# A change to a kernel

A Trainium2 kernel in raw Bass. Each change is traced through the code before it is run; then its result is given, and at the end why.

## The inputs

From the reference program:

~~~python
D_MODEL = 1024
BATCH = 1
SEQ = 512
DEPTH = 2
GRID_W = 64
CTX_LEN = 256
ROPE_BASE = 10000.0
Q_BLOCK = 128
EPS = 1e-6
MLA_HEADS = D_MODEL // 128
MLA_NOPE = 64
MLA_ROPE = 32
MLA_QK = MLA_NOPE + MLA_ROPE
MLA_V = 64
Q_LORA = 3 * D_MODEL // 8
KV_LORA = D_MODEL // 4
MLA_IN = Q_LORA + KV_LORA + MLA_ROPE
CONV_CH = D_MODEL // 2
CONV_K = 31
EVEN_IN = MLA_IN + 2 * CONV_CH
EVEN_OUT = MLA_HEADS * MLA_V + CONV_CH
RW_N = 64
RW_HEADS = D_MODEL // 128
RW_DIM = RW_HEADS * RW_N
DECAY_LORA = 64
ICLR_LORA = 64
GATE_LORA = 128
SHIFT_K = 3
RW_IN = 3 * RW_DIM + 2 * DECAY_LORA + 2 * ICLR_LORA + GATE_LORA
GN_EPS = 64e-5
NA_HEADS = D_MODEL // 128
NA_DIM = 64
WIN_H = 8
WIN_W = 16
NA_IN = 3 * NA_HEADS * NA_DIM
ODD_IN = RW_IN + NA_IN
ODD_OUT = RW_DIM + NA_HEADS * NA_DIM
N_EXPERTS = 16
D_EXPERT = D_MODEL
EC_FACTOR = 2
N_HEADS = 16
HEAD_DIM = D_MODEL // N_HEADS
HD = N_HEADS * HEAD_DIM
ROT_DIM = HEAD_DIM // 4
ROPE_THETA = 500000.0
N_KV_GROUPS = 2
CMP_LEN = 32
def setup_inputs(seed=0):
    out = dict(first_inputs(seed))
    for name, value in second_inputs(seed + 1).items():
        if name != "x":
            out[name + "_2"] = value
    return out
def setup_inputs(seed=0):
    import zlib
    import numpy as np
    out = dict(_drawn_inputs(seed))
    spreads = {}
    factors = {'norm1_g': 3.21,
     'mla_q_norm': 8.0,
     'mla_kv_norm': 7.194,
     'mla_q_g': 8.0,
     'mla_k_g': 8.0,
     'cv_dw_b': 5.405,
     'cv_ln_g': 4.174,
     'cv_ln_b': 8.0,
     'rw_w2': 4.635,
     'rw_k_k': 4.117,
     'rw_k_a': 3.308,
     'rw_r_k': 2.944,
     'rw_gn_g': 5.622,
     'rw_gn_b': 8.0,
     'na_q_g': 8.0,
     'na_k_g': 8.0,
     'na_rpb': 6.93,
     'a_norm_2': 4.938,
     'a_b_f_2': 2.942,
     'a_q_gain_2': 8.0,
     'a_k_gain_2': 7.623,
     'kv_norm_2': 8.0,
     'kc_pe_2': 8.0,
     'vc_pe_2': 63.198,
     'kc_gain_2': 8.0,
     'ks_gain_2': 8.0,
     'kw_gain_2': 8.0,
     'b_norm_2': 8.0,
     'b_b_gate_2': 49.39,
     'b_q_gain_2': 8.0,
     'f_norm_2': 2.744,
     'f_conv_b_2': 5.716}
    for name, (base, spread) in spreads.items():
        noise = np.random.default_rng([zlib.crc32(name.encode()), seed]).standard_normal(out[name].shape)
        drawn = base * np.exp(spread * noise) if base else spread * noise
        out[name] = __import__('jax').numpy.asarray(drawn.astype(out[name].dtype))
    for name, factor in factors.items():
        out[name] = (out[name] * factor).astype(out[name].dtype)
    return out
~~~

## The kernel

This version passes the check below. Parts that the changes do not touch are left out, as marked.

~~~python
from contextlib import ExitStack
import concourse.bass as bass
import numpy as np
from concourse import mybir
F32 = mybir.dt.float32
F32R = mybir.dt.float32r
I32 = mybir.dt.int32
ALU = mybir.AluOpType
ACT = mybir.ActivationFunctionType
AX_X = mybir.AxisListType.X
P = 128
D = 1024
KD = D // P
SEQ = 512
CTX = 256
LT = SEQ // P
CT = CTX // P
NT = LT + CT
TOK = SEQ + CTX
EPS = 1e-6
# ... lines 21 to 24 left out
    turn = 0
    LOW, HALF = 100, 66
    def __init__(self, nc):
        self.nc = nc
    def __enter__(self):
        self.ctx = ExitStack()
# ... lines 31 to 34 left out
    def sb(self, name, shape, dt=F32):
        return self.ctx.enter_context(self.nc.sbuf_tensor(f"{name}_{Stage.turn}", shape, dt))
    def ps(self, name, shape, dt=F32):
        return self.ctx.enter_context(self.nc.psum_tensor(f"{name}_{Stage.turn}", shape, dt))
    def sem(self, name):
        s = self.nc.alloc_semaphore(f"{name}_{Stage.turn}", num=self.next)
        self.next += 1
        self.sems.append(s)
        return s
    def block(self):
        self.ctx.enter_context(ExitStack())
        return self.ctx.enter_context(self.nc.Block(no_gpsimd_drain=True))
# ... lines 47 to 51 left out
    def __init__(self, eng, sem):
        self.eng, self.sem, self.n = eng, sem, 0
# ... lines 54 to 57 left out
def load_all(nc, pairs, ahead=(), ahead_landed=None, mod=None):
# ... lines 59 to 72 left out
def modulation(nc, cT, sc, ada_w, ada_b, modT, gates, mod_dram, ident, first=(), rest=()):
    W, HK, NL, NP = 512, KD // 2, 4, 3
# ... lines 75 to 81 left out
        land = st.sb("ada_landing", [P, NL, HK, W])
        wh, wl = (st.sb(f"ada_{n}", [P, NP, HK, W], F32R) for n in ("hi", "lo"))
        mod = st.sb("mod", [2, 6 * D])
        bias = st.sb("ada_bias", [2, 6 * D])
# ... lines 86 to 187 left out
class Ahead:
    def __init__(self, nc, ctx, sc, ident, w, b, rows, first, count, low, sums=None):
        self.nc, self.sc, self.ident, self.rows = nc, sc, ident, rows
        self.wv, self.b = w.rearrange("(k p) n -> p k n", p=P), b
        self.first, self.count = first, count
        self.ring = ctx.enter_context(nc.sbuf_tensor(f"ada_ring_{first}", [P, 2, KD, AHEAD_W], F32))
        self.sums = ctx.enter_context(nc.sbuf_tensor(f"ada_rows_{first}", [2, count, AHEAD_W], F32))[:, :, :] \
            if sums is None else sums
        names = ["landed0", "landed1", "bias_landed", "summed", "kept", "stored"]
        sems = [nc.alloc_semaphore(f"ada_{n}_{first}", num=low + i) for i, n in enumerate(names)]
        self.landed, (self.bias_landed, self.summed, self.kept, self.stored) = sems[:2], sems[2:]
# ... lines 199 to 233 left out
def norm_turn(nc, x, width, outT, segments, ident, keep=None, lowT=None):
    K = width // P
    tiles = [t for s in segments for t in range(s[0], s[0] + s[1])]
    n = len(tiles)
    t0 = tiles[0]
    with Stage(nc) as st:
        junk = st.sb("squares", [P, width])
        xn = keep if keep is not None else st.sb("normed", [P, n, width])
        ss = st.sb("sum_squares", [P, n])
        rms = st.sb("mean_square", [P, n])
        rt = st.sb("root", [P, n])
        rs = st.sb("inverse_root", [P, n])
        ps = [st.ps(f"turn_ps{i}", [P, 512]) for i in range(4)]
        squared = st.sem("squared")
        mean_ready = st.sem("mean_ready")
        root_ready = st.sem("root_ready")
# ... lines 250 to 260 left out
        def _(act):
            for i, t in enumerate(tiles):
                if i:
                    act.wait_ge(squared, i)
                nc.scalar.activation(junk[:, :], x[:, t, 0:width], ACT.Square, accum_out=ss[:, i:i + 1]) \
                    .then_inc(squared, 1)
            act.wait_ge(mean_ready, 1)
            nc.scalar.activation(rt[:, :], rms[:, :], ACT.Sqrt).then_inc(root_ready, 1)
            if lowT is not None:
                u = 0
                for first, count, gain, shift in segments:
                    for k in range(K):
# ... lines 273 to 276 left out
                        else:
                            ins = nc.scalar.activation(to, src, ACT.Identity, scale=gain[:, k:k + 1],
                                                       bias=shift[:, k:k + 1])
# ... lines 280 to 282 left out
        def _(dve):
            dve.wait_ge(squared, n)
            nc.vector.tensor_scalar(rms[:, :], ss[:, :], 1.0 / width, EPS, ALU.mult, ALU.add).then_inc(mean_ready, 1)
            dve.wait_ge(root_ready, 1)
            nc.vector.reciprocal(rs[:, :], rt[:, :]).then_inc(inv_ready, 1)
# ... lines 288 to 316 left out
        def _(pool):
            for u, (first, count, gain, shift, k) in enumerate(units if shifted else ()):
                pool.wait_ge(kept, u + 1)
                nc.gpsimd.tensor_scalar(lowT[:, k, first * P:(first + count) * P], part[:, u % 4, 0:count * P],
                                        shift[:, k:k + 1], None, ALU.add).then_inc(low_ready, 1)
        @block.tensor
        def _(pe):
            u = 0
            for first, count, gain, shift in segments:
                pe.wait_ge(normed, first - t0 + count)
                for k in range(K):
                    if u >= 4:
                        pe.wait_ge(kept, u - 3)
                    for j in range(count):
                        mm = nc.tensor.transpose(ps[u % 4][:, j * P:(j + 1) * P],
# ... lines 332 to 338 stand in the diff
    pieces = [(job, a, min(a + PW, job[2])) for job in jobs for a in range(0, job[2], PW)]
    whole_tiles = sorted({t for job in jobs for t in job[3]}) if whole is not None else []
    def units(piece):
        job, a, b = piece
        if job[0] == "tok":
            return [(t,) for t in job[3]]
        return [(f, r) for f in range(a // P, b // P) for r in job[3]]
    before = [sum(len(units(p)) for p in pieces[:c]) for c in range(len(pieces) + 1)]
    with Stage(nc) as st:
        land = st.sb("w_landing", [P, RING, K, PW])
        wh, wl = (st.sb(f"w_{n}", [P, RING, K, PW], F32R) for n in ("hi", "lo"))
        ps = [st.ps(f"lin_ps{i}", [P, 512]) for i in range(NB)]
        landed = [st.sem(f"w_landed{i}") for i in range(RING)]
        low_landed = [st.sem(f"low_landed{k}") for k in range(K if low_from is not None else 0)]
        beside_done = st.sem("beside_done")
# ... lines 354 to 362 left out
        def _(sp):
            for c, (job, a, b) in enumerate(pieces):
                if c >= RING:
                    sp.wait_ge(split, c - RING + 1)
                sp.dma_start(land[:, c % RING, :, 0:b - a], wv[:, :, job[1] + a:job[1] + b]).then_inc(landed[c % RING], 16)
# ... lines 368 to 370 left out
        def _(pool):
            for k in range(len(low_landed)):
                pool.dma_start(hl[:, k, :], low_from[:, k, :]).then_inc(low_landed[k], 16)
            for dst, src in beside:
                pool.dma_start(dst, src).then_inc(beside_done, 16)
            if beside:
                pool.wait_ge(beside_done, 16 * len(beside))
# ... lines 378 to 409 left out
        def _(act):
            def hi_part(c):
                if c < len(pieces):
                    _, a, b = pieces[c]
                    act.wait_ge(landed[c % RING], 16 * (c // RING + 1))
                    if c >= RING:
                        act.wait_ge(summed, before[c - RING + 1])
# ... lines 417 to 425 left out
        def _(dve):
            chain = Chain(dve, chained)
            def lo_part(c):
                if c < len(pieces):
                    _, a, b = pieces[c]
                    dve.wait_ge(hi_ready, c + 1)
                    nc.vector.tensor_tensor(wl[:, c % RING, :, 0:b - a], land[:, c % RING, :, 0:b - a],
                                            wh[:, c % RING, :, 0:b - a].bitcast(F32), ALU.subtract).then_inc(split, 1)
            lo_part(0)
            for i, t in enumerate(whole_tiles):
                cols = slice(t * P, (t + 1) * P)
                dve.wait_ge(rows_hi, i + 1)
                nc.vector.tensor_tensor(hl[:, :, cols], whole[:, :, cols], hh[:, :, cols].bitcast(F32), ALU.subtract) \
                    .then_inc(rows_split, 1)
            for c in range(1, RING):
                lo_part(c)
            u = 0
            for c, piece in enumerate(pieces):
                job, a, b = piece
                for unit in units(piece):
                    dve.wait_ge(summed, u + 1)
                    if job[0] == "tok":
                        ins = job[4](ps[u % NB][:, 0:b - a], chain, *unit, a, b)
                    else:
                        ins = job[4](ps[u % NB][:, 0:unit[1][1] - unit[1][0]], chain, *unit)
# ... lines 451 to 456 stand in the diff
    chunks = [(job, g) for job in jobs for g in range(2)]
    with Stage(nc) as st:
        land = st.sb("w_landing", [P, NL, HK, 512])
        wh, wl = (st.sb(f"w_{n}", [P, NP, HK, 512], F32R) for n in ("hi", "lo"))
        ps = [[st.ps(f"lin_ps{i}_{t}", [P, 512]) for t in range(B)] for i in range(2)]
        landed = [st.sem(f"w_landed{i}") for i in range(NL)]
# ... lines 463 to 469 left out
        rows = [sum(len(j[2]) for j in jobs[:n]) for n in range(len(jobs) + 1)]
        @block.sync
        def _(sp):
            for c, ((c0, width, _, _), g) in enumerate(chunks):
                if c >= NL:
                    sp.wait_ge(split, c - NL + 1)
                sp.dma_start(land[:, c % NL, :, 0:width], wv[g][:, :, c0:c0 + width]).then_inc(landed[c % NL], 16)
        @block.tensor
        def _(pe):
            for c, ((c0, width, tiles, _), g) in enumerate(chunks):
                n = c // 2
                pe.wait_ge(split, c + 1)
                if n >= 2 and g == 0:
                    pe.wait_ge(kept, rows[n - 1])
# ... lines 484 to 494 left out
        def _(act):
            for c, ((c0, width, _, _), g) in enumerate(chunks):
                act.wait_ge(landed[c % NL], 16 * (c // NL + 1))
# ... lines 498 to 502 left out
        def _(dve):
# ... lines 504 to 509 left out
            def keep_rows(n):
                c0, width, tiles, keep = jobs[n]
                for i, t in enumerate(tiles):
                    if i < len(tiles) - 1:
                        dve.wait_ge(summed, rows[n] - n + i + 1)
                    else:
                        dve.wait_ge(used, 2 * n + 2)
                    keep(ps[n % 2][i][:, 0:width], chain, t).then_inc(kept, 1)
# ... lines 518 to 523 left out
def head_norm(nc, z, tiles, heads, dim, gain, pre=None, rope=None, scale=1.0, mod=None, pieces=()):
    n = len(tiles)
    with Stage(nc) as st:
        sq = st.sb("squares", [P, n, heads, dim])
        ss = st.sb("sum_squares", [P, n, heads])
        rt = st.sb("root", [P, n, heads])
        assembled = st.sem("assembled")
        squared = st.sem("squared")
        mean_ready = st.sem("mean_ready")
        root_ready = st.sem("root_ready")
# ... lines 534 to 555 left out
        def _(act):
            if pre:
                act.wait_ge(assembled, 1)
            for i, t in enumerate(tiles):
                nc.scalar.activation(sq[:, i], z[:, t], ACT.Square).then_inc(squared, 1)
            act.wait_ge(mean_ready, 1)
# ... lines 562 to 565 left out
        def _(dve):
# ... lines 567 to 584 left out
            if rope:
                rtiles, c0, halves, w, cos, sin = rope
                W = halves * 2 * w
# ... lines 588 to 606 left out
def turn(nc, jobs, ident, split=False, rows=None, beside=()):
# ... lines 608 to 695 left out
def attention(nc, units, ident, scale, dv=64, beside=()):
# ... lines 697 to 710 left out
        scored = st.sem("scored")
# ... lines 712 to 824 left out
def glu_padded(nc, a, gate, hp, pad):
    with Stage(nc) as st:
# ... lines 827 to 830 left out
        def _(act):
            nc.scalar.activation(gate, gate, ACT.Sigmoid).then_inc(sig, 1)
# ... lines 833 to 840 left out
def depthwise_steps(nc, hp, w, bias, acc):
    CK, CC = w.shape[2], hp.shape[1]
# ... lines 843 to 856 left out
def layer_norm_rows(nc, x, tiles, width):
    n = len(tiles)
    with Stage(nc) as st:
        stats = st.sb("stats", [P, n, 6])
        mv = st.sb("mean_var", [P, n, 2])
        rt = st.sb("root", [P, n])
        var_ready = st.sem("var_ready")
        root_ready = st.sem("root_ready")
# ... lines 865 to 867 left out
        def _(act):
            act.wait_ge(var_ready, 1)
            nc.scalar.activation(rt[:, :], rt[:, :], ACT.Sqrt).then_inc(root_ready, 1)
        @block.vector
        def _(dve):
            chain = Chain(dve, chained)
            for i, t in enumerate(tiles):
                last = nc.vector.bn_stats(stats[:, i, :], x[:, t, 0:width])
            chain(last)
            for i in range(n):
                last = nc.vector.bn_aggr(mv[:, i, :], stats[:, i, :])
            chain(last)
            nc.vector.tensor_scalar(rt[:, :], mv[:, :, 1], EPS, None, ALU.add).then_inc(var_ready, 1)
            dve.wait_ge(root_ready, 1)
# ... lines 882 to 885 left out
def silu_turn(nc, x, tiles, width, outT, gain, bias, ident):
    K = width // P
    groups = [tiles[i:i + 4] for i in range(0, len(tiles), 4)]
    with Stage(nc) as st:
# ... lines 890 to 893 left out
        jobs = [(k, g) for g in groups for k in range(K)]
# ... lines 895 to 903 left out
        def _(act):
            for u, (k, g) in enumerate(jobs):
                act.wait_ge(turned, u + 1)
                nc.scalar.activation(outT[:, k, g[0] * P:(g[-1] + 1) * P], ps[u % 4][:, 0:len(g) * P], ACT.Silu,
                                     bias=bias[:, k:k + 1], scale=gain[:, k:k + 1]).then_inc(kept, 1)
N_EXP = 16
def expert_rows(nt):
    LR = 2 * SEQ // N_EXP
    CR = 2 * CTX // N_EXP if nt > LT else 0
    return LR, CR, [(0, LT, 0, LR)] + ([(LT, CT, LR, LR + CR)] if CR else [])
def modulated_gains(nc, g, modT, part, gm, plus=0.0):
    with Stage(nc) as st:
        block = st.block()
        @block.vector
        def _(dve):
# ... lines 919 to 924 stand in the diff
    LR, CR, seqs = expert_rows(nt)
    R = LR + CR
    RT = R if CR else P
    rows_of = [0] * LT + [1] * (nt - LT)
    NROW = 2 if CR else 1
    E = N_EXP
    HK, QK, NL, NP = KD // 2, KD // 4, 4, 3
    order = [(w, 0, q) for w in (w1, w3) for q in range(4)]
    for e in range(1, E):
        order += [(w1, e, q) for q in range(4)] + [(w3, e, q) for q in range(4)] + [(w2, e - 1, q) for q in range(4)]
    order += [(w2, E - 1, q) for q in range(4)]
    G1, GE = 8, 12
# ... lines 937 to 954 stand in the diff
        left = st.sb("left", [E, nt * P])
        topv = st.sb("top_values", [E, R])
        top8 = st.sb("top_index", [E, R], mybir.dt.uint32)
# ... lines 958 to 960 left out
        nT = st.sb("normedT", [P, KD, nt * P])
        with nc.sbuf_tensor(f"normed_rows_{i}", [P, nt, D], F32) as h:
            pass
        wl = [st.sb(f"w_lo{c}", [P, QK, D], F32R) for c in range(NP)]
        p1 = st.ps("gate_ps", [P, D])
        p3 = st.ps("up_ps", [P, D])
        py = st.ps("down_ps", [P, D])
# ... lines 968 to 977 stand in the diff
        a_turned, top_ready, top_turned = st.sem("affinity_turned"), st.sem("top_ready"), st.sem("top_turned")
        idx_ready = st.sem("tokens_ready")
        chained = st.sem("chained")
# ... lines 981 to 999 left out
        def _(sp):
            def load(g):
                w, e, q = order[g]
                if g >= NL:
                    sp.wait_ge(split, g - NL + 1)
# ... lines 1005 to 1014 stand in the diff
            for t in range(nt):
                sp.wait_ge(h_ready, t + 1)
                sp.dma_start(tile_rows(t, h_dram), h[:, t, :]).then_inc(h_stored, 16)
            for row, (t0, n, r0, r1) in enumerate(seqs):
                sp.dma_start(g2r[r0:r1, :], mod_dram[row, 5 * D:6 * D].partition_broadcast(r1 - r0)) \
                    .then_inc(g2_landed, 16)
            for t in range(nt):
                sp.dma_start(tile_rows(t, sum_dram), x[:, t, :]).then_inc(x_stored, 16)
            for g in range(NL, len(order)):
                load(g)
            sp.wait_ge(y_added, 16 * E)
            for t in range(nt):
                sp.dma_start(x[:, t, :], tile_rows(t, sum_dram)).then_inc(x_back, 16)
            sp.wait_ge(x_back, 16 * nt)
        @block.gpsimd
        def _(pool):
# ... lines 1031 to 1035 left out
            pool.wait_ge(h_stored, 16 * nt)
            gather(0)
            gather(1)
            pool.wait_ge(x_stored, 16 * nt)
# ... lines 1040 to 1046 left out
                nc.gpsimd.indirect_dma_start(out=sum_dram,
                                             out_offset=bass.IndirectOffsetOnAxis(ap=idx[:, e:e + 1], axis=0),
                                             in_=ys[e % 2], in_offset=None, compute_op=ALU.add).then_inc(y_added, 16)
# ... lines 1050 to 1055 stand in the diff
                    pe.wait_ge(n_kept, 2 * (t - 1))
                for k in range(KD):
# ... lines 1058 to 1070 stand in the diff
            mm.then_inc(a_turned, 1)
            pe.wait_ge(top_ready, 1)
            nc.tensor.transpose(misc[1][0:R, 0:E], topv[:, :], ident[0:E, 0:E])
            nc.tensor.transpose(misc[1][0:R, E:2 * E], topi[:, :], ident[0:E, 0:E]).then_inc(top_turned, 1)
            def turn_rows(e):
                pe.wait_ge(gathered[e % 2], 16 * (e // 2 + 1))
                for half in range(2):
                    for kk in range(HK):
                        k = half * HK + kk
                        mm = nc.tensor.transpose(misc[half][:, kk * R:(kk + 1) * R], rows[e % 2][:, k * P:(k + 1) * P],
                                                 ident[0:R, 0:R])
                    mm.then_inc(rows_turned, 1)
            def quarter(out, v, g):
                pe.wait_ge(split, g + 1)
                q, c = order[g][2], g % NP
                for kk in range(QK):
                    k = q * QK + kk
                    first, last = k == 0, k == KD - 1
                    for n in range(2):
                        cols = slice(n * 512, (n + 1) * 512)
                        nc.tensor.matmul(out[0:R, cols], v[0][:, k, :], wh[c][:, kk, cols], start=first, stop=False,
                                         skip_group_check=True)
                        nc.tensor.matmul(out[0:R, cols], v[0][:, k, :], wl[c][:, kk, cols], start=False, stop=False,
                                         skip_group_check=True)
# ... lines 1095 to 1132 left out
        def _(act):
            def hi_part(g):
                if g >= len(order):
                    return
                act.wait_ge(landed[g % NL], 16 * (g // NL + 1))
                if g >= NP:
                    act.wait_ge(used, g - NP + 1)
                nc.scalar.activation(wh[g % NP][:, :, :], land[g % NL][:, :, :], ACT.Copy).then_inc(hi_ready, 1)
# ... lines 1141 to 1145 left out
                                         ACT.Copy).then_inc(done, 1)
            def silu(e):
                act.wait_ge(used, (4 if e == 0 else G1 + (e - 1) * GE + 4))
# ... lines 1149 to 1166 stand in the diff
                hi_part(g)
            turned_hi(misc, R, xs[0], 0, rows_turned, xs_hi)
            for g in range(NP, G1):
# ... lines 1170 to 1188 left out
        def _(dve):
# ... lines 1190 to 1204 left out
            def hidden(e, used_up):
                dve.wait_ge(silu_ready, e + 1)
                dve.wait_ge(used, used_up)
                tt(hid[0:R, :], p3[0:R, :], hid[0:R, :], ALU.mult).then_inc(hid_ready, 1)
            def rows_out(e, used_up):
                dve.wait_ge(used, used_up)
                if e >= 2:
# ... lines 1212 to 1229 stand in the diff
            dve.wait_ge(scored, 1)
            chain(nc.vector.tensor_reduce(m[:, :], pl, AX_X, ALU.max))
            tt(ex[:, :, :], pl, m[:, :].unsqueeze(2).broadcast_to(wide), ALU.subtract).then_inc(ready, 1)
            dve.wait_ge(expd, 1)
            chain(nc.vector.tensor_reduce(s[:, :], ex[:, :, :], AX_X, ALU.add))
            chain(nc.vector.reciprocal(s[:, :], s[:, :]))
# ... lines 1236 to 1252 left out
            dve.wait_ge(h_stored, 16 * nt)
# ... lines 1254 to 1263 left out
            for f in range(E - 1):
# ... lines 1265 to 1270 left out
                hidden(f + 1, g0 + 8)
# ... lines 1272 to 1277 left out
                rows_out(f, g0 + GE)
            turned_lo(misc, RT, hT[0], hT[1], E - 1, hid_hi, hid_kept)
            lo_part(G1 + GE * (E - 1) + 3)
# ... lines 1281 to 1287 stand in the diff
        def sb(name, shape, c=ctx):
            return c.enter_context(nc.sbuf_tensor(name, shape, F32))
        with nc.sbuf_tensor("h1T_low_0", [P, KD, TOK], F32R) as hl:
            pass
        catT = sb("mixedT", [P, KD, TOK])
        with ExitStack() as c1:
            gm = sb("gm1_0", [P, 2, KD], c1)
            U = sb("mla_in", [P, NT, QL + KVL + RD], c1)
            modulated_gains(nc, d["norm1_g"][:, 0, :], modT, 1, gm)
            tiles = list(range(NT))
            M = QL + KVL + RD
            with ExitStack() as c2:
                A = sb("conv_a", [P, 4, TOK], c2)
                G = sb("conv_gate", [P, 4, TOK], c2)
                with nc.sbuf_tensor("h1T_0", [P, KD, TOK], F32R) as hT:
# ... lines 1303 to 1309 left out
                           [("tok", 0, M, tiles, keepU),
                            ("feat", M, CONV, [(0, SEQ), (SEQ, TOK)], keepF(A)),
                            ("feat", M + CONV, CONV, [(0, SEQ), (SEQ, TOK)], keepF(G))])
# ... lines 1313 to 1316 left out
            V = sb("kv_0", [P, NT, H8, 128], c1)
            Z = sb("qk_0", [P, NT, H8, DQ], c1)
# ... lines 1319 to 1340 left out
            def assemble(chain):
                last = nc.vector.tensor_copy(Z[:, :, :, 0:64].rearrange("p t h d -> p (t h) d"),
                                             V[:, :, :, 0:64].rearrange("p t h d -> p (t h) d"))
                for t in tiles:
                    last = nc.vector.tensor_copy(Z[:, t, :, 64:DQ], U[:, t, QL + KVL:].unsqueeze(1)
# ... lines 1346 to 1351 left out
            for h in range(H8):
                for t in range(NT):
                    lo, hi = (0, NT) if t < LT else (LT, NT)
# ... lines 1355 to 1358 left out
                    units.append((mms, n, [V[:, j, h, 64:128] for j in range(lo, hi)], O[:, t, h * 64:(h + 1) * 64]))
            acc = U[:, :, :].rearrange("p t m -> p (t m)")[:, 0:4 * TOK].rearrange("p (c t) -> p c t", c=4)
            attention(nc, units, ident, DQ ** -0.5, beside=depthwise_steps(nc, hp, cst["cv_w"], cst["cv_b"], acc))
            cr = vr[:, :, 0:CONV]
            turn(nc, [([acc[:, c, t * P:(t + 1) * P] for c in range(4)], cr[:, t, :], None) for t in tiles], ident)
            layer_norm_rows(nc, cr, tiles, CONV)
# ... lines 1365 to 1372 stand in the diff
            nc.sbuf_tensor(f"mixedT_lo_{Stage.turn}", [P, K, n], F32R) as hl:
        turns = [0]
        def keep(ps, chain, t, a, b):
            to = x[:, t, a:b]
            i = turns[0] % 2
# ... lines 1378 to 1384 stand in the diff
    linear_split(nc, hh, hl, w, [(c, 512, tiles, keep(c)) for c in (0, 512)], RING=2)
def store_rows(nc, x, out, n):
    with Stage(nc) as st:
# ... lines 1388 to 1394 left out
NCHUNK = TOK // RC
LEVELS = 7
RW = 512
DECAY = float(np.exp(-0.5))
def wkv_direction(nc, back, LW, CC, AD, U, kk, V, Y, S, em, etm, mid, spare, spare2, cst):
# ... lines 1400 to 1413 left out
    LC = LV - 1
    with Stage(nc) as st:
# ... lines 1416 to 1428 left out
        Z0, MT, QB, QK = ([buf(f"{n}{g}") for g in range(2)] for n in ("XT", "MT", "QBT", "QKT"))
        Z = (Z0, [spared(5 + g) for g in range(2)])
# ... lines 1431 to 1818 left out
        keepm = st.sb("keep", [P, 4 * TOK])
# ... lines 1820 to 1871 left out
def head_unit_keys(nc, U, kk, T, cst, mod):
    with Stage(nc) as st:
# ... lines 1874 to 1879 left out
        root = st.sem("root_ready")
# ... lines 1881 to 1891 left out
        def _(dve):
# ... lines 1893 to 1900 left out
            dve.wait_ge(root, 1)
# ... lines 1902 to 1914 left out
        def _(act):
# ... lines 1916 to 1918 left out
            nc.scalar.activation(inv[:, :, :], inv[:, :, :], ACT.Sqrt).then_inc(root, 1)
            mod.scalar(act, pieces, mod_ps)
GN_EPS = 64e-5
def group_norm_gate(nc, Y, T, d, gn_g, gn_b, catT, ident, mod):
    with Stage(nc) as st:
# ... lines 1924 to 1931 left out
        root = st.sem("root_ready")
# ... lines 1933 to 1945 left out
        def _(act):
            act.wait_ge(var, 1)
            nc.scalar.activation(va[:, :], va[:, :], ACT.Sqrt).then_inc(root, 1)
            mod.scalar(act, pieces, mod_ps)
        @block.vector
        def _(dve):
# ... lines 1952 to 1963 left out
            dve.wait_ge(root, 1)
            chain(nc.vector.reciprocal(va[:, :], va[:, :]))
            chain(tt(y3, y3, va[:, :].unsqueeze(2).broadcast_to(wide), ALU.mult))
            rows = [P, LT, RW]
# ... lines 1968 to 1972 left out
            for k in range(4):
                dve.wait_ge(turned, k + 1)
                nc.vector.tensor_copy(catT[:, k, :], ps[k][:, :])
        @block.tensor
        def _(pe):
# ... lines 1978 to 1982 left out
            pe.wait_ge(done, LT)
            for k in range(4):
                for t in range(LT):
# ... lines 1986 to 1999 stand in the diff
        hh = ctx.enter_context(nc.sbuf_tensor("h1T_hi_1", [P, KD, TOK], F32R))
        low_dram = nc.dram_tensor("h1T_low_1", (P, KD, TOK), F32R).ap()
        x_kept = nc.dram_tensor("x_kept", (P, LT, D), F32).ap()
        modulated_gains(nc, d["norm1_g"][:, 1, :], modT, 1, gm, plus=1.0)
        with ExitStack() as c1:
            VN = sb("na_v", [P, NT, NAD], c1)
            Q = x[:, LT:NT, :].rearrange("p t (u v) -> p (t u) v", v=NAD)
            K = catT[:, :, :].rearrange("p k t -> p (k t)")[:, 0:NT * NAD].rearrange("p (t v) -> p t v", v=NAD)
            def keep(buf):
                return lambda ps, chain, t, a, b: nc.vector.tensor_copy(buf[:, t, a:b], ps)
            with nc.sbuf_tensor("h1T_low_1a", [P, KD, TOK], F32R) as hl:
                norm_turn(nc, x, D, hh, [(0, LT, gm[:, 0, :], modT[:, 0, :, 0]), (LT, CT, gm[:, 1, :], modT[:, 0, :, 1])],
                          ident, lowT=hl)
                linear(nc, (hh, hl), KD, d["od_w_in"],
                       [("tok", RWI, 512, tiles[:LT], keep(Q)), ("tok", RWI + 512, 512, tiles, keep(K)),
                        ("tok", RWI + 1024, 512, tiles, keep(VN))],
                       beside=[(low_dram, hl[:, :, :]), (x_kept, x[:, 0:LT, :])])
# ... lines 2017 to 2024 left out
            with ExitStack() as c2:
                bias = sb("na_bias", [P, H8, NDR, 64], c2)
# ... lines 2027 to 2041 left out
        U = sb("rk", [P, 8, TOK])
        T = sb("lora_in", [P, 3, TOK])
        V = sb("v_rows", [P, NT, RW])
        VF = x[:, 0:LT, :].rearrange("p t d -> p (t d)")[:, 0:4 * TOK].rearrange("p (j t) -> p j t", j=4)
        with nc.sbuf_tensor("h1T_low_1b", [P, KD, TOK], F32R) as hl:
# ... lines 2047 to 2060 left out
            linear(nc, (hh, hl), KD, d["od_w_in"],
                   [("feat", 0, 512, rg, shifted(U, 0, 0)), ("feat", 512, 512, rg, shifted(U, 4, 4)),
                    ("feat", 1024, 512, rg, shifted(VF, 0, 8)), ("feat", 1536, 384, rg, shifted(T, 0, 12))], RING=2,
                   low_from=low_dram)
            turn(nc, [([VF[:, j, t * P:(t + 1) * P] for j in range(4)], V[:, t, :], None) for t in tiles], ident)
        kk, LW = hT[:, 0:4, :], hT[:, 4:8, :]
        with ExitStack() as c1:
# ... lines 2068 to 2075 left out
            with ExitStack() as c2:
                CC, AD = (sb(n, [P, 4, TOK], c2) for n in ("log_w_sum", "rate"))
# ... lines 2078 to 2081 left out
                for dr in range(2):
                    vector_steps(nc, lambda chain: nc.vector.memset(S[:, :, :], 0.0))
                    decay_and_rate(nc, dr, T, LW, CC, AD, em, etm, mid, d, cst)
                    wkv_direction(nc, dr == 1, LW, CC, AD, U, kk, V, Y, S[:, :, :], em, etm, mid,
                                  catT[:, 0:4, :], x[:, 0:LT, :], cst)
# ... lines 2087 to 2095 stand in the diff
    with Stage(nc) as st:
        fT = st.sb("fT", [H16, SEQ])
        ab = st.sb("abs", [H16, SEQ])
        ex = st.sb("exp", [H16, SEQ])
        ones = st.sb("ones", [H16, SEQ])
# ... lines 2101 to 2115 left out
        def _(act):
            act.wait_ge(absed, 1)
            nc.scalar.activation(ex[:, :], ab[:, :], ACT.Exp, scale=-1.0).then_inc(exped, 1)
            act.wait_ge(exped, 1)
            nc.scalar.activation(ex[:, :], ex[:, :], ACT.Ln, bias=1.0).then_inc(logged, 1)
# ... lines 2121 to 2147 left out
def forgetting(nc, d, x, cst):
    ident = cst["ident"]
    tiles = list(range(LT))
    with ExitStack() as ctx:
        def sb(name, shape, c=ctx):
            return c.enter_context(nc.sbuf_tensor(name, shape, F32))
        def sbr(name, shape, c=ctx):
            return c.enter_context(nc.sbuf_tensor(name, shape, F32R))
        hs = sbr("haT", [P, 2, KD, SEQ])
        hh, hl = hs[:, 0], hs[:, 1]
        qs = hs[:, :, :, :].rearrange("p a k t -> p (a k) t")
        V, Q = (sb(n, [P, LT, D]) for n in ("fa_v", "fa_q"))
        c1 = ctx.enter_context(ExitStack())
        K = sb("fa_k", [P, LT, D], c1)
# ... lines 2162 to 2165 left out
        def keep(buf, c, w=512):
            return lambda ps, chain, t: nc.vector.tensor_copy(buf[:, t, c:c + w], ps)
        jobs = [(i * D + c, 512, tiles, keep(b, c)) for i, b in enumerate((Q, K, V)) for c in (0, 512)]
# ... lines 2169 to 2177 left out
        for buf, gain, scale in ((Q, "a_q_gain", 0.125), (K, "a_k_gain", 1.0)):
            head_norm(nc, buf[:, :, :].rearrange("p t (h d) -> p t h d", h=H16), tiles, H16, 64, cst[gain],
                      scale=scale)
# ... lines 2181 to 2192 left out
def conv_ffn(nc, d, layer, x, cst):
    ident = cst["ident"]
    fw, fb = cst["f_conv_w"][:, layer], cst["f_conv_b"][:, layer]
    NL, NP, UP = 4, 3, 2 * F_TILES
# ... lines 2197 to 2199 left out
        hh, hl = (ctx.enter_context(nc.sbuf_tensor(f"ffn_inT_{n}{layer}", [P, KD, SEQ], F32R)) for n in ("hi", "lo"))
        norm_turn(nc, x, D, hh, [(0, LT, cst["f_norm"][:, layer, :], None)], ident, lowT=hl)
        st = ctx.enter_context(Stage(nc))
        gh, gl = (st.sb(f"hidden_{n}", [P, F_TILES, SEQ], F32R) for n in ("hi", "lo"))
        land = st.sb("w_chunks", [P, NL, D])
# ... lines 2205 to 2215 left out
        hid = st.sem("hidden_ready")
# ... lines 2217 to 2357 left out
        hid = st.sb("cmp_hidden", [P, 2, 2, 2, 32])
# ... lines 2359 to 2436 left out
        scored = st.sem("scored")
# ... lines 2438 to 2510 left out
def sparse_attention(nc, d, x, cst):
    ident = cst["ident"]
    tiles = list(range(LT))
    with ExitStack() as ctx:
        def sb(name, shape, c=ctx):
            return c.enter_context(nc.sbuf_tensor(name, shape, F32))
# ... lines 2517 to 2527 left out
        def keep(buf, c=0, w=P):
            return lambda ps, chain, t: nc.vector.tensor_copy(buf[:, t, c:c + w], ps)
        with ExitStack() as c1:
# ... lines 2531 to 2540 left out
            cmp_landed = nc.alloc_semaphore("cmp_landed", num=Stage.LOW + 2 * Stage.HALF)
# ... lines 2542 to 2569 left out
        hh, hl = hs[:, 0], hs[:, 1]
        qs = hs[:, :, :, :].rearrange("p a k t -> p (a k) t")
        norm_turn(nc, x, D, hh, [(0, LT, cst["b_norm"], None)], ident, lowT=hl)
        Q = sb("nb_q", [P, LT, D])
        linear_split(nc, hh, hl, d["b_w_in"], [(c, 512, tiles, keep(Q, c, 512)) for c in (0, 512)] +
                     [(D, 48, tiles, keep(gt, 0, 48))])
        head_norm(nc, Q[:, :, :].rearrange("p t (h d) -> p t h d", h=H16), tiles, H16, 64, cst["b_q_gain"],
                  scale=0.125, rope=(tiles, 0, 1, 8, cos[:, :, :], sin[:, :, :]))
# ... lines 2578 to 2615 left out
def build(nc, d, out):
    with ExitStack() as ctx:
        def sb(name, shape, dt=F32):
            return ctx.enter_context(nc.sbuf_tensor(name, shape, dt))
# ... lines 2620 to 2622 left out
        cst = {n: sb(n, list(d[n].shape)) for n in names}
# ... lines 2624 to 2626 left out
        loads = [(x[:, 0:LT, :], d["x"].rearrange("(t p) d -> p t d", p=P)),
# ... lines 2628 to 2631 left out
        cst = {n: a[...] for n, a in cst.items()}
        d = dict(d) | {"norm1_g": cst["norm1_g"]}
        silu_c = sb("silu_c", [P, KD, 2])
        mod_dram = [nc.dram_tensor(f"mod_rows_{i}", (2, 6 * D), F32).ap() for i in range(2)]
        modT = [sb(f"modT{i}", [P, 2, KD, 2]) for i in range(2)]
        beyond = Stage.LOW + 2 * Stage.HALF + 1
        lows = {0: beyond, 11: beyond + 6, 19: beyond + 12}
        def ahead(c, first, count, sums=None):
            return Ahead(nc, c, silu_c[:, :, :], cst["ident"], d["ada_w"][1], d["ada_b"][1], mod_dram[1], first, count,
                         lows[first], sums)
        columns = [(modT[1][:, part, :, row], mod_dram[1][row, part * D:(part + 1) * D].rearrange("(k p) -> p k", p=P))
                   for part in range(2) for row in range(2)]
# ... lines 2644 to 2653 stand in the diff
        sparse_attention(nc, d, x, cst)
        conv_ffn(nc, d, 1, x, cst)
        store_rows(nc, x, out, LT)
def host_inputs(a):
# ... lines 2658 to 2660 left out
    o["x"], o["ctx"] = a["x"][0], a["ctx"][0]
# ... lines 2662 to 2665 left out
    o["norm2_g"] = a["norm2_g"]
    for n in ("ev_w_in", "ev_w_out", "mla_w_uq", "mla_w_ukv"):
# ... lines 2668 to 2691 left out
    before = (i[:, None] < i[None, :]).astype(np.float32)
# ... lines 2693 to 2732 left out
    Stage.turn = 0
# ... lines 2734 to 2739 left out
~~~

## The check

Each version is built for the chip and then run in the instruction-level simulator with its race detector on. The run must end, and the outputs must be finite and agree with the reference within bounds. A version can fail by a data race, a semaphore race, a deadlock, NaN or inf, wrong values, a read of memory that it has not written, or a refusal by the build. The simulator fills memory that was never written with NaN and refuses most reads of bytes that still belong to an earlier tile. The race detector takes semaphore waits and drains, with what follows from them, as order. Queue order serves between TensorE's matmuls and transposes, except in the row-tile case below; on another engine it does not order a compute instruction's write after an earlier compute instruction's read, whatever the distance. It also counts as data races, when nothing orders them, two engines on one PSUM bank and 32-partition quadrant, reads included; two matmuls from different row tiles of one tiling mode into one bank and quadrant; and two Pool instructions in which different Q7 cores both read or both write the same 16 partitions, the cores being counted from each operand's start partition. A wait on an engine's compute instruction covers its earlier compute instructions. Most reads of SBUF or PSUM bytes last written under another tensor's name are refused, padding included.

## Change 1, to the kernel above

~~~diff
--- before.py
+++ after.py
@@ -332,7 +332,7 @@
                                                  xn[:, first - t0 + j, k * P:(k + 1) * P], ident)
                     mm.then_inc(turned, 1)
                     u += 1
-def linear(nc, h, K, w, jobs, RING=3, whole=None, low_from=None, beside=(), mod=None):
+def linear(nc, h, K, w, jobs, RING=3, whole=None, low_from=None, beside=(), mod=None, then=None):
     hh, hl = h
     PW, NB = 256, 8
     wv = w.rearrange("(k p) n -> p k n", p=P)
@@ -451,6 +451,9 @@
                     ins.then_inc(kept, 1)
                     u += 1
                 lo_part(c + RING)
+                if c == 1 and then is not None:
+                    dve.wait_ge(beside_done, 16 * len(beside))
+                    then()
 def linear_split(nc, hh, hl, w, jobs, RING=3):
     HK, NL, NP, B = KD // 2, RING, RING, 4
     wv = w.rearrange("(g k p) n -> g p k n", p=P, k=HK)
@@ -919,6 +922,20 @@
             for row in range(2):
                 nc.vector.scalar_tensor_tensor(out=gm[:, row, :], in0=modT[:, part, :, row], scalar=plus, in1=g,
                                                op0=ALU.add, op1=ALU.mult)
+class RowGains:
+    def __init__(self, nc, ctx, d, i, rows, mod_dram):
+        self.nc, self.rows = nc, rows
+        self.shared = ctx.enter_context(nc.sbuf_tensor(f"gains_then_rows_{Stage.turn}", [P, 4, D], F32))
+        self.hid = ctx.enter_context(nc.sbuf_tensor(f"gain_then_hidden_{Stage.turn}", [P, D], F32))
+        self.gain, self.shift = self.shared[:, 0:2, :], self.shared[:, 2:4, :]
+        self.loads = [(self.hid[:, :], d["norm2_g"][i].partition_broadcast(P))]
+        for r in range(rows):
+            self.loads.append((self.gain[:, r, :], mod_dram[r, 4 * D:5 * D].partition_broadcast(P)))
+            self.loads.append((self.shift[:, r, :], mod_dram[r, 3 * D:4 * D].partition_broadcast(P)))
+    def combine(self):
+        for r in range(self.rows):
+            self.nc.vector.scalar_tensor_tensor(out=self.gain[:, r, :], in0=self.gain[:, r, :], scalar=1.0,
+                                                in1=self.hid[:, :], op0=ALU.add, op1=ALU.mult)
 def mixture(nc, d, i, x, nt, mod_dram, cst):
     ident = cst["ident"]
     w1, w3, w2 = d["moe_w1"][i], d["moe_w3"][i], d["moe_w2"][i]
@@ -937,18 +954,18 @@
     h_dram = nc.dram_tensor(f"normed_dram_{i}", (nt * P, D), F32).ap()
     sum_dram = nc.dram_tensor(f"summed_dram_{i}", (nt * P, D), F32).ap()
     with Stage(nc) as st:
-        land = [st.sb(f"w_quarter{c}", [P, QK, D]) for c in range(NL)]
+        land = [st.sb(f"w_quarter{c}", [P, QK, D]) for c in range(nt // 2)]
+        gains = RowGains(nc, st.ctx, d, i, NROW, mod_dram)
+        land += [st.sb(f"w_quarter{c}", [P, QK, D]) for c in range(nt // 2, NL)]
         wh = [st.sb(f"w_hi{c}", [P, QK, D], F32R) for c in range(NP)]
         xs = [st.sb(f"rowsT{c}", [P, KD, R], F32R) for c in range(2)]
         hT = [st.sb(f"hiddenT{c}", [P, KD, R], F32R) for c in range(2)]
-        hid = st.sb("hidden", [P, D])
+        hid, shared, gain, shift = gains.hid, gains.shared, gains.gain, gains.shift
         g2r = st.sb("row_gain", [R, D])
-        shared = st.sb("gains_then_rows", [P, 4, D])
-        gain, shift = shared[:, 0:2, :], shared[:, 2:4, :]
         rows, ys = [shared[0:R, c, :] for c in range(2)], [shared[0:R, 2 + c, :] for c in range(2)]
-        ng = hid
         rw = st.sb("router", [P, KD, E])
         ss, rs = (st.sb(n, [P, nt]) for n in ("sum_squares", "inverse_root"))
+        eps = st.sb("eps", [P, 1])
         junk = st.sb("squares", [P, D])
         ex = st.sb("affinity", [P, nt, E])
         m, s = st.sb("row_max", [P, nt]), st.sb("row_sum", [P, nt])
@@ -968,10 +985,10 @@
         misc = [st.ps(f"misc_ps{c}", [P, 512]) for c in range(2)]
         pl = misc[0][:, 0:nt * E].rearrange("p (t e) -> p t e", e=E)
         landed = [st.sem(f"quarter_landed{c}") for c in range(NL)]
-        consts = st.sem("gains_landed")
         router_landed = st.sem("router_landed")
         g2_landed = st.sem("row_gain_landed")
-        squared, mean_ready, root_ready = st.sem("squared"), st.sem("mean_ready"), st.sem("root_ready")
+        squared, root_ready = st.sem("squared"), st.sem("root_ready")
+        eps_ready = st.sem("eps_ready")
         h_ready, h_stored, x_stored = st.sem("h_ready"), st.sem("h_stored"), st.sem("x_stored")
         n_turned, n_kept, scored = st.sem("normed_turned"), st.sem("normed_kept"), st.sem("scored")
         ready, expd, soft = st.sem("logits_ready"), st.sem("exp_ready"), st.sem("softmax_ready")
@@ -1005,10 +1022,6 @@
                 src = w[e, q * QK * P:(q + 1) * QK * P, :]
                 sp.dma_start(land[g % NL][:, :, :], src.rearrange("(k p) n -> p k n", p=P)) \
                     .then_inc(landed[g % NL], 16)
-            sp.dma_start(ng[:, :], d["norm2_g"][i].partition_broadcast(P)).then_inc(consts, 16)
-            for r in range(NROW):
-                sp.dma_start(gain[:, r, :], mod_dram[r, 4 * D:5 * D].partition_broadcast(P)).then_inc(consts, 16)
-                sp.dma_start(shift[:, r, :], mod_dram[r, 3 * D:4 * D].partition_broadcast(P)).then_inc(consts, 16)
             sp.dma_start(rw[:, :, :], d["moe_router"][i].rearrange("(k p) e -> p k e", p=P)).then_inc(router_landed, 16)
             for g in range(NL):
                 load(g)
@@ -1050,6 +1063,14 @@
         @block.tensor
         def _(pe):
             bank = (p3, py)
+            def logits(t):
+                if t == 0:
+                    pe.wait_ge(router_landed, 16)
+                pe.wait_ge(n_kept, 2 * t + 2)
+                for k in range(KD):
+                    mm = nc.tensor.matmul(pl[:, t, :], nT[:, k, t * P:(t + 1) * P], rw[:, k, :],
+                                          start=(k == 0), stop=(k == KD - 1), skip_group_check=True)
+                return mm
             for t in range(nt):
                 pe.wait_ge(h_ready, t + 1)
                 if t >= 2:
@@ -1058,13 +1079,9 @@
                     mm = nc.tensor.transpose(bank[t % 2][:, k * P:(k + 1) * P], h[:, t, k * P:(k + 1) * P], ident)
                     if k % HK == HK - 1:
                         mm.then_inc(n_turned, 1)
-            pe.wait_ge(router_landed, 16)
-            for t in range(nt):
-                pe.wait_ge(n_kept, 2 * t + 2)
-                for k in range(KD):
-                    mm = nc.tensor.matmul(pl[:, t, :], nT[:, k, t * P:(t + 1) * P], rw[:, k, :],
-                                          start=(k == 0), stop=(k == KD - 1), skip_group_check=True)
-            mm.then_inc(scored, 1)
+                if t:
+                    logits(t - 1)
+            logits(nt - 1).then_inc(scored, 1)
             pe.wait_ge(soft, 1)
             for t in range(nt):
                 mm = nc.tensor.transpose(p1[0:E, t * P:(t + 1) * P], ex[:, t, :], ident)
@@ -1149,18 +1166,24 @@
                 if e:
                     act.wait_ge(hid_turned, 2 * e)
                 nc.scalar.activation(hid[0:R, :], p1[0:R, :], ACT.Silu).then_inc(silu_ready, 1)
-            for t in range(nt):
+            def root(t):
                 if t:
                     act.wait_ge(squared, t)
                 nc.scalar.activation(junk[:, :], x[:, t, :], ACT.Square, accum_out=ss[:, t:t + 1]).then_inc(squared, 1)
-            act.wait_ge(mean_ready, 1)
-            nc.scalar.activation(rs[:, :], ss[:, :], ACT.Sqrt).then_inc(root_ready, 1)
+                act.wait_ge(squared, t + 1)
+                nc.scalar.activation(rs[:, t:t + 1], ss[:, t:t + 1], ACT.Sqrt, bias=eps[:, :], scale=1.0 / D) \
+                    .then_inc(root_ready, 1)
+            act.wait_ge(eps_ready, 1)
+            for t in range(min(3, nt)):
+                root(t)
             for t in range(nt):
                 for half in range(2):
                     act.wait_ge(n_turned, 2 * t + half + 1)
                     nc.scalar.activation(nT[:, half * HK:(half + 1) * HK, t * P:(t + 1) * P],
                                          (p3, py)[t % 2][:, half * 512:(half + 1) * 512]
                                          .rearrange("p (k r) -> p k r", k=HK), ACT.Copy).then_inc(n_kept, 1)
+                if t + 3 < nt:
+                    root(t + 3)
             act.wait_ge(ready, 1)
             nc.scalar.activation(ex[:, :, :], ex[:, :, :], ACT.Exp).then_inc(expd, 1)
             for g in range(NP):
@@ -1212,18 +1235,12 @@
                     dve.wait_ge(y_added, 16 * (e - 1))
                 nc.vector.scalar_tensor_tensor(out=ys[e % 2], in0=py[0:R, :], scalar=gall[:, e:e + 1],
                                                in1=g2r[0:R, :], op0=ALU.mult, op1=ALU.mult).then_inc(y_ready, 1)
-            dve.wait_ge(consts, 16 * (1 + 2 * NROW))
-            for r in range(NROW):
-                last = nc.vector.scalar_tensor_tensor(out=gain[:, r, :], in0=gain[:, r, :], scalar=1.0, in1=ng[:, :],
-                                                      op0=ALU.add, op1=ALU.mult)
-            chain(last)
+            nc.vector.memset(eps[:, :], EPS).then_inc(eps_ready, 1)
             if RT > R:
                 nc.vector.memset(hid[R:RT, :], 0.0)
-            dve.wait_ge(squared, nt)
-            nc.vector.tensor_scalar(ss[:, :], ss[:, :], 1.0 / D, EPS, ALU.mult, ALU.add).then_inc(mean_ready, 1)
-            dve.wait_ge(root_ready, 1)
-            chain(nc.vector.reciprocal(rs[:, :], rs[:, :]))
             for t in range(nt):
+                dve.wait_ge(root_ready, t + 1)
+                chain(nc.vector.reciprocal(rs[:, t:t + 1], rs[:, t:t + 1]))
                 chain(nc.vector.scalar_tensor_tensor(out=h[:, t, :], in0=x[:, t, :], scalar=rs[:, t:t + 1],
                                                      in1=gain[:, rows_of[t], :], op0=ALU.mult, op1=ALU.mult))
                 tt(h[:, t, :], h[:, t, :], shift[:, rows_of[t], :], ALU.add).then_inc(h_ready, 1)
@@ -1281,7 +1298,7 @@
             rows_out(E - 1, G1 + GE * (E - 1) + 4)
 QL, KVL, RD, DQ = 384, 256, 32, 96
 CONV = 512
-def even_layer(nc, d, x, modT, gates, cst, ahead, next_loads):
+def even_layer(nc, d, x, modT, gates, cst, mod_dram, ahead, next_loads):
     ident = cst["ident"]
     seg = lambda g: [(0, LT, g, None), (LT, CT, g, None)]
     with ExitStack() as ctx:
@@ -1365,8 +1382,10 @@
             silu_turn(nc, cr, tiles, CONV, catT[:, 4:8, :], cst["cv_g"], cst["cv_lb"], ident)
             turn(nc, [([O[:, t, k * P:(k + 1) * P] for t in ts], catT[:, k, ts[0] * P:(ts[-1] + 1) * P], None)
                       for ts in (range(LT), range(LT, NT)) for k in range(4)], ident)
-        add_gated(nc, catT, KD, d["ev_w_out"], x, list(range(NT)), lambda t: gates[:, 0 if t < LT else 1, :])
-def add_gated(nc, inT, K, w, x, tiles, gate):
+        gains = RowGains(nc, ctx, d, 0, 2, mod_dram)
+        add_gated(nc, catT, KD, d["ev_w_out"], x, list(range(NT)), lambda t: gates[:, 0 if t < LT else 1, :], gains.loads,
+                  gains.combine)
+def add_gated(nc, inT, K, w, x, tiles, gate, beside, then):
     n = inT.shape[2]
     with nc.sbuf_tensor(f"gated_{Stage.turn}", [P, 2, 256], F32) as tmp, \
             nc.sbuf_tensor(f"mixedT_hi_{Stage.turn}", [P, K, n], F32R) as hh, \
@@ -1378,7 +1397,7 @@
             turns[0] += 1
             chain(nc.vector.tensor_tensor(tmp[:, i, 0:b - a], ps, gate(t)[:, a:b], ALU.mult))
             return nc.vector.tensor_tensor(to, to, tmp[:, i, 0:b - a], ALU.add)
-        linear(nc, (hh, hl), K, w, [("tok", 0, D, tiles, keep)], RING=3 if n == TOK else 2, whole=inT)
+        linear(nc, (hh, hl), K, w, [("tok", 0, D, tiles, keep)], whole=inT, beside=beside, then=then)
 def add_split(nc, hh, hl, w, x, tiles):
     def keep(c):
         return lambda ps, chain, t: nc.vector.tensor_tensor(x[:, t, c:c + 512], x[:, t, c:c + 512], ps, ALU.add)
@@ -1986,14 +2005,14 @@
                     mm = nc.tensor.transpose(ps[k][:, t * P:(t + 1) * P], Y[:, t, k * P:(k + 1) * P], ident)
                 mm.then_inc(turned, 1)
 NDR = 14
-def odd_layer(nc, d, x, modT, gates, gate_row, cst, ahead):
+def odd_layer(nc, d, x, modT, gates, cst, mod_dram, ahead):
     ident = cst["ident"]
     RWI, NAD = 1920, 512
     tiles = list(range(NT))
-    with ExitStack() as ctx:
+    with ExitStack() as outer, ExitStack() as ctx:
         def sb(name, shape, c=ctx):
             return c.enter_context(nc.sbuf_tensor(name, shape, F32))
-        catT = sb("mixedT_1", [P, KD, SEQ])
+        catT = sb("mixedT_1", [P, KD, SEQ], outer)
         gm = sb("gm1_1", [P, 2, KD])
         with nc.sbuf_tensor("h1T_1", [P, KD, TOK], F32) as hT:
             pass
@@ -2087,9 +2106,11 @@
             gn = sb("gn", [P, 2, RW], c1)
             mod = ahead(c1, 19, 5)
             load_all(nc, [(gn[:, 0, :], d["gn_g"].partition_broadcast(P)), (gn[:, 1, :], d["gn_b"].partition_broadcast(P)),
-                          (x[:, 0:LT, :], x_kept), (gates[:, 0, :], gate_row.partition_broadcast(P))], mod=mod)
+                          (x[:, 0:LT, :], x_kept), (gates[:, 0, :], mod_dram[0, 2 * D:3 * D].partition_broadcast(P))], mod=mod)
             group_norm_gate(nc, Y, T, d, gn[:, 0, :], gn[:, 1, :], catT, ident, mod)
-        add_gated(nc, catT, KD, d["od_w_out"], x, tiles[:LT], lambda t: gates[:, 0, :])
+        ctx.close()
+        gains = RowGains(nc, outer, d, 1, 1, mod_dram)
+        add_gated(nc, catT, KD, d["od_w_out"], x, tiles[:LT], lambda t: gates[:, 0, :], gains.loads, gains.combine)
 F_TILES = 2816 // P
 NCMP = (SEQ - 32) // 16 + 1
 def forget_sums(nc, F, b_f, negs, ident):
@@ -2644,10 +2665,10 @@
         with nc.sbuf_tensor("gates0", [P, 2, D], F32) as gates:
             modulation(nc, cst["conds"], silu_c, d["ada_w"][0], d["ada_b"][0], modT[0], gates, mod_dram[0], cst["ident"],
                        needed, loads)
-            even_layer(nc, d, x, modT[0], gates, cst, ahead, columns)
+            even_layer(nc, d, x, modT[0], gates, cst, mod_dram[0], ahead, columns)
             mixture(nc, d, 0, x, NT, mod_dram[0], cst)
         with nc.sbuf_tensor("gates1", [P, 1, D], F32) as gates:
-            odd_layer(nc, d, x, modT[1], gates, mod_dram[1][0, 2 * D:3 * D], cst, ahead)
+            odd_layer(nc, d, x, modT[1], gates, cst, mod_dram[1], ahead)
             mixture(nc, d, 1, x, LT, mod_dram[1], cst)
         forgetting(nc, d, x, cst)
         conv_ffn(nc, d, 0, x, cst)
~~~

### Trace

1. Hunks in order.
- `linear` gains `then`; after piece 1 DVE waits `beside_done` and calls it.
- `RowGains` is new: `gains_then_rows_{Stage.turn}` [P,4,D], `gain_then_hidden_{Stage.turn}` [P,D], a load list, and `combine`.
- `mixture` allocates nt//2 quarters, then a `RowGains`, then the other quarters; `eps` is added; `ng`, `consts` and `mean_ready` go.
- SP loses the gain loads.
- PE interleaves `logits(t-1)` with the transposes.
- ACT does Square and Sqrt per tile with an `eps` bias.
- DVE loses the gain combine and takes one reciprocal per tile.
- `even_layer` and `odd_layer` build a `RowGains` and pass its loads and `combine` to `add_gated`, which always uses RING=3.
- `odd_layer` puts `catT` in `outer` and closes `ctx` early; `build` passes `mod_dram`.

2. Does `then` hang or run too early? In even there are 1+2*2=5 loads, so Pool adds 80 to `beside_done` and DVE waits `16 * len(beside)` = 80. In odd there are 3 loads and the wait is 48. Jobs of 1024 columns with PW=256 give pieces c=0..3, so c==1 is reached once. Pool's DMAs wait on nothing that DVE does later. Only the full total is waited for, so sharing one semaphore is sound.

3. Is `combine` legal? `gain[:, r, :]` is in0 and out with identical access, `hid` is in1, all in SBUF from partition 0, fp32, scalar immediate 1.0. The two rows are disjoint, and `hid` is only read. Nothing in this stage reads the result.

4. Are the DRAM rows there? Even reads `mod_dram[0]`, filled by `modulation` one call up. Odd reads `mod_dram[1]` columns 3D..5D; the last `ahead(c1, 19, 5)` is passed to `load_all` and `group_norm_gate` before this. The storing lines are left out, but the passing `mixture` read the same rows and the passing code read 2D..3D at this spot.

5. Do the two allocations of gains meet at one address? Even: below them in the layer is `catT`, 8*768*4 = 24576 bytes; `c1` is closed. In `mixture` nt//2 = 3 quarters of 2*1024*4 = 8192 give 24576. Odd: `catT` is 8*512*4 = 16384 in `outer`, `ctx` is closed; `mixture` has 2 quarters, 16384. The enclosing `gates` is the same in both. Each `RowGains` allocates `shared` then `hid`. The addresses agree, and that is the mechanism that carries the values across.

6. Who writes `gain` and `shift` before `mixture` reads them, and under what name? Inside `mixture` the DMAs `sp.dma_start(gain[:, r, :], ...)` and `shift` are removed. `mixture` calls `RowGains(nc, st.ctx, d, i, NROW, mod_dram)` but uses neither `gains.loads` nor `gains.combine`. The only writes are by the layer's object, in `linear`. That object was made with name `gains_then_rows_{Stage.turn}` before `add_gated`. Say turn is T there. `linear` opens a `Stage`, whose `sb` names (`w_landing_{turn}`) depend on the turn.

7. Could the turn be unchanged in `mixture`? The lines of `__enter__` that follow `ExitStack()` are left out, yet `Stage.turn` exists to number stages. One whole stage (`linear`) lies between, and `mixture`'s `RowGains` sits inside another. If the step happens on entry, the second name is T+2; on exit, T+1. Either differs from T. The new tensor is thus another tensor over the same bytes.

8. The first read: DVE in tile 0 runs `scalar_tensor_tensor(out=h[:, 0, :], in0=x[:, 0, :], scalar=rs[:, 0:1], in1=gain[:, rows_of[0], :] ...)`. Those bytes were last written by `combine` under `gains_then_rows_T`, and are now read as `gains_then_rows_` with another number. The check refuses most reads of bytes last written under another tensor's name. `shift`, last written by DMA, would follow. By contrast `normed_rows_{i}` opens a space and passes on the same handle `h`, so its name never changes; that idiom is not used here.

9. Space during even's `linear`: land, wh, wl 3*24576 = 73728; hh and hl 49152; tmp 2048; catT 24576; gains 20480; gates 8192; x 24576. That is 202752 against about 208 KiB usable, leaving about 10,100 for the constants. Their list is left out, so the total cannot be closed; a build refusal stays a small possibility. Odd: 73728+32768+2048+16384+20480+4096+24576 = 174080, comfortable.

10. ACT and DVE in `mixture`. `eps` is written by the memset, and `eps_ready` >= 1 is waited for by ACT. root(0): Square makes `squared` 1, the wait for 1 precedes the Sqrt. root(1) waits 1 before overwriting `junk`. With nt=6, root(0..2) run first, root(3) after tile 0's two copies, root(5) after tile 2. DVE's tile 3 needs `root_ready` 4, which needs n_turned 2, which needs h_ready 1: no cycle. The reciprocal of column t touches a column that ACT never revisits. The bias is a [P,1] operand, which the Trainium skill's "ScalarE: Activation LUTs" allows.

11. PE: t=0 transposes p3; t=1 transposes py, then logits(0) waits `n_kept` 2, supplied by ACT after tile 0. t=2 waits 2*(1)=2 before reusing p3. The last logits(5) waits 12 and increments `scored`. Logits go to `misc[0]`, which has no reader before `scored`; start=True clears the bank's bits, but each finished group keeps its data, as "PSUM — Partial Sum Buffer" says.

12. `hid` rows 64..127 are cleared in the nt=4 case before use, and the rest is written by `silu`, so `hid` itself meets no foreign-name read in the printed lines. Removed `mean_ready` and `consts` leave no printed wait behind.

13. Weighing: synchronization, addresses and arithmetic hold. The certain fault on every schedule is `mixture`'s first read of `gain` under a name that never wrote it. The space sum is only a possible earlier refusal. The forecast is a refused read of another tensor's data in the first `mixture`.

Verdict before the run: it reads memory that it has not written, or goes out of bounds (chance of passing: 12 in 100).

### Result

The version read memory that it had not written, or went out of bounds.

~~~text
RuntimeError: Attempt to read data for sbuf tensor gains_then_rows_20 (id: 123) accessed memory that's potentially conflicting with
  - gains_then_rows_18 (line 928, 
~~~

## Trying a fix

Step 8 found it. `gains_then_rows_20` is the tensor that `mixture` reads. `gains_then_rows_18`, allocated at line 928 in `RowGains`, is the layer's tensor, which the loads and `combine` wrote. `mixture` has to read through the layer's handles and only reserve their bytes.

~~~diff
--- before.py
+++ after.py
@@ -937,5 +937,5 @@
             self.nc.vector.scalar_tensor_tensor(out=self.gain[:, r, :], in0=self.gain[:, r, :], scalar=1.0,
                                                 in1=self.hid[:, :], op0=ALU.add, op1=ALU.mult)
-def mixture(nc, d, i, x, nt, mod_dram, cst):
+def mixture(nc, d, i, x, nt, mod_dram, cst, gains):
     ident = cst["ident"]
     w1, w3, w2 = d["moe_w1"][i], d["moe_w3"][i], d["moe_w2"][i]
@@ -956,5 +956,5 @@
     with Stage(nc) as st:
         land = [st.sb(f"w_quarter{c}", [P, QK, D]) for c in range(nt // 2)]
-        gains = RowGains(nc, st.ctx, d, i, NROW, mod_dram)
+        st.sb("gains_place", [P, 5, D])
         land += [st.sb(f"w_quarter{c}", [P, QK, D]) for c in range(nt // 2, NL)]
         wh = [st.sb(f"w_hi{c}", [P, QK, D], F32R) for c in range(NP)]
@@ -1386,4 +1386,5 @@
         add_gated(nc, catT, KD, d["ev_w_out"], x, list(range(NT)), lambda t: gates[:, 0 if t < LT else 1, :], gains.loads,
                   gains.combine)
+        return gains
 def add_gated(nc, inT, K, w, x, tiles, gate, beside, then):
     n = inT.shape[2]
@@ -2112,4 +2113,5 @@
         gains = RowGains(nc, outer, d, 1, 1, mod_dram)
         add_gated(nc, catT, KD, d["od_w_out"], x, tiles[:LT], lambda t: gates[:, 0, :], gains.loads, gains.combine)
+        return gains
 F_TILES = 2816 // P
 NCMP = (SEQ - 32) // 16 + 1
@@ -2666,9 +2668,9 @@
             modulation(nc, cst["conds"], silu_c, d["ada_w"][0], d["ada_b"][0], modT[0], gates, mod_dram[0], cst["ident"],
                        needed, loads)
-            even_layer(nc, d, x, modT[0], gates, cst, mod_dram[0], ahead, columns)
-            mixture(nc, d, 0, x, NT, mod_dram[0], cst)
+            gains = even_layer(nc, d, x, modT[0], gates, cst, mod_dram[0], ahead, columns)
+            mixture(nc, d, 0, x, NT, mod_dram[0], cst, gains)
         with nc.sbuf_tensor("gates1", [P, 1, D], F32) as gates:
-            odd_layer(nc, d, x, modT[1], gates, cst, mod_dram[1], ahead)
-            mixture(nc, d, 1, x, LT, mod_dram[1], cst)
+            gains = odd_layer(nc, d, x, modT[1], gates, cst, mod_dram[1], ahead)
+            mixture(nc, d, 1, x, LT, mod_dram[1], cst, gains)
         forgetting(nc, d, x, cst)
         conv_ffn(nc, d, 0, x, cst)
~~~

Both mixtures now read `gain` and `shift` under the names that wrote them, as `h` already outlives its own allocation. The placeholder takes 5*1024*4 = 20480 bytes at offset 24576 or 16384, exactly the space of the two handles, and is never accessed, so the space total is unchanged. What remains is a fault that the refusal hid: a race in the interleaved router work, or an unfinished store of `mod_dram[1]` that the odd layer's loads would meet. The printed waits make the first unlikely. Chance of passing: 82 in 100.

The patched version passed the check.

The run confirms that reading through the layer's handles satisfies the check, with no second fault; the patched version was not run on a chip. The patch changes neither address nor order, so the program does the same as before and only the check is quiet. It gives up nothing. That `mixture` "has to read through the layer's handles" is too strong: its own loads would also serve, at the change's cost. The equal offsets remain unasserted.

## Why change 1 failed

The rule that decides the case comes from the stated check: most reads of bytes last written under another tensor's name are refused, even where both tensors cover the same bytes. Before the change `mixture` loaded and combined its gains itself, under its own name. By the printed code only the checker objects, since the values already lay where `mixture` reads them.

The trace in hindsight. Steps 6 to 8 decided it, and they hold. The difference between the two printed turn numbers fits step 7's T and T+2, so the turn advances on entry; step 7 had to leave this open because those lines of `__enter__` are left out. Recounted: 202752 bytes in step 9, 24576 and 16384 in step 5, waits of 80 and 48 in step 2; all hold. The version got past the build, so step 9's doubt over space is settled. Step 4 rests partly on left-out stores; the patched version's pass is consistent with it.

To carry over. When a change leaves data in place for a later stage to read, check that the reader uses the handle that was written; for most reads, equal addresses under another tensor's name do not satisfy this checker.
